# A change to a kernel

A Trainium2 kernel in raw Bass. Each change is traced through the code before it is run; then its result is given, and at the end why.

## The inputs

From the reference program:

~~~python
D_MODEL = 1024
BATCH = 1
SEQ = 256
DEPTH = 2
HEAD_DIM = 64
D_FF = 2816
MACARON_WEIGHT = 0.5
NORM_EPS = 1e-6
QBLK = 128
GATHER_QBLK = 16
NEG_INF = -1e30
FORCE_SCORE = 1e9
REL_BUCKETS = 32
REL_MAX_DIST = 1024
A_SLOT = 0
C_SLOT = 8
D_SLOT = 16
REL_SLOTS = 24
A_HEADS = 8
A_KV_HEADS = 2
A_WINDOW = 128
B_HEADS = 8
MLA_Q_RANK = 256
MLA_KV_RANK = 128
MLA_NOPE = 64
MLA_ROPE = 32
MLA_V = 64
ROPE_THETA = 10000.0
C_HEADS = 8
C_KV_HEADS = 2
CMP_BLOCK = 32
CMP_STRIDE = 16
CMP_HIDDEN = 256
SEL_BLOCK = 64
SEL_TOPK = 8
NSA_WINDOW = 256
D_HEADS = 8
MOBA_BLOCK = 256
MOBA_TOPK = 3
AB_COLS = (A_HEADS * HEAD_DIM, A_KV_HEADS * HEAD_DIM, A_KV_HEADS * HEAD_DIM, MLA_Q_RANK, MLA_KV_RANK, MLA_ROPE)
CD_COLS = (C_HEADS * HEAD_DIM,) + (C_KV_HEADS * HEAD_DIM,) * 6 + (3 * C_HEADS,) + (D_HEADS * HEAD_DIM,) * 3
AB_OUT = A_HEADS * HEAD_DIM + B_HEADS * MLA_V
CD_OUT = C_HEADS * HEAD_DIM + D_HEADS * HEAD_DIM
kernel_name = 'hybrid_swa_mla_nsa_moba_macaron'
def setup_inputs(seed: int = 0) -> dict:
    key = jax.random.key(seed)
    keys = iter(jax.random.split(key, 64))
    def normal(shape, scale):
        return scale * jax.random.normal(next(keys), shape, jnp.float32)
    def dense(fan_in, fan_out):
        return normal((fan_in, fan_out), fan_in ** -0.5)
    def gain(n):
        return 1.0 + normal((n,), 0.05)
    def add_ffn(d, prefix):
        d[prefix + '_pre'] = gain(D_MODEL)
        d[prefix + '_post'] = gain(D_MODEL)
        d[prefix + '_wg'] = dense(D_MODEL, D_FF)
        d[prefix + '_wu'] = dense(D_MODEL, D_FF)
        d[prefix + '_wd'] = dense(D_FF, D_MODEL)
    d = {}
    d['x'] = normal((BATCH, SEQ, D_MODEL), 1.0)
    d['rel_bias_table'] = normal((REL_BUCKETS, REL_SLOTS), 0.3)
    add_ffn(d, 'l0_ffn1')
    d['l0_mix_pre'] = gain(D_MODEL)
    d['l0_mix_post'] = gain(D_MODEL)
    d['l0_w_in'] = dense(D_MODEL, sum(AB_COLS))
    d['l0_sinks'] = normal((A_HEADS,), 0.5)
    d['l0_mla_q_norm'] = gain(MLA_Q_RANK)
    d['l0_mla_w_uq'] = dense(MLA_Q_RANK, B_HEADS * (MLA_NOPE + MLA_ROPE))
    d['l0_mla_kv_norm'] = gain(MLA_KV_RANK)
    d['l0_mla_w_ukv'] = dense(MLA_KV_RANK, B_HEADS * (MLA_NOPE + MLA_V))
    d['l0_w_out'] = dense(AB_OUT, D_MODEL)
    add_ffn(d, 'l0_ffn2')
    add_ffn(d, 'l1_ffn1')
    d['l1_mix_pre'] = gain(D_MODEL)
    d['l1_mix_post'] = gain(D_MODEL)
    d['l1_w_in'] = dense(D_MODEL, sum(CD_COLS))
    d['l1_nsa_pe_k'] = normal((CMP_BLOCK, HEAD_DIM), 0.3)
    d['l1_nsa_pe_v'] = normal((CMP_BLOCK, HEAD_DIM), 0.3)
    d['l1_nsa_wk1'] = dense(CMP_BLOCK * HEAD_DIM, CMP_HIDDEN)
    d['l1_nsa_wk2'] = dense(CMP_HIDDEN, HEAD_DIM)
    d['l1_nsa_wv1'] = dense(CMP_BLOCK * HEAD_DIM, CMP_HIDDEN)
    d['l1_nsa_wv2'] = dense(CMP_HIDDEN, HEAD_DIM)
    d['l1_w_out'] = dense(CD_OUT, D_MODEL)
    add_ffn(d, 'l1_ffn2')
    return d
def setup_inputs(seed=0):
    import zlib
    import numpy as np
    out = dict(_drawn_inputs(seed))
    spreads = {}
    factors = {'l0_sinks': 7.022,
     'l0_ffn2_post': 3.419,
     'l1_ffn1_post': 3.712,
     'l1_nsa_pe_k': 5.097,
     'l1_ffn2_pre': 2.966,
     'l1_ffn2_post': 4.397,
     'l1_mix_post': 3.24}
    for name, (base, spread) in spreads.items():
        noise = np.random.default_rng([zlib.crc32(name.encode()), seed]).standard_normal(out[name].shape)
        drawn = base * np.exp(spread * noise) if base else spread * noise
        out[name] = jnp.asarray(drawn.astype(out[name].dtype))
    for name, factor in factors.items():
        out[name] = (out[name] * factor).astype(out[name].dtype)
    return out
~~~

## The kernel

This version passes the check below. Parts that the changes do not touch are left out, as marked.

~~~python
import math
from contextlib import ExitStack
import numpy as np
import concourse.bass as bass
from concourse import mybir
F32 = mybir.dt.float32
F32R = mybir.dt.float32r
ALU = mybir.AluOpType
ACT = mybir.ActivationFunctionType
AX = mybir.AxisListType.X
P = 128
SEQ = 256
TILES = SEQ // P
D = 1024
KD = D // P
DFF = 2816
EPS = 1e-6
BIG = 1e30
HEAD = 64
HEADS = 8
BUCKETS, SLOTS, MAX_DIST = 32, 24, 1024
MLA_Q, MLA_KV, NOPE, ROPE = 256, 128, 64, 32
MLA_K = NOPE + ROPE
CMP_BLOCK, CMP_STRIDE, CMP_HID = 32, 16, 256
NCMP = (SEQ - CMP_BLOCK) // CMP_STRIDE + 1
CPAD = 16
CROW = 32
FB = 256
FBLOCKS = DFF // FB
FC = FB // P
PEEL = 3
MAIN = KD * 512
DOWN = FC * D
FFNS = ("l0_ffn1", "l0_ffn2", "l1_ffn1", "l1_ffn2")
STAGES = ("l0_ffn1", "l0_mix", "l0_ffn2", "l1_ffn1", "l1_mix", "l1_ffn2")
MIX0_BLOCKS = ((512, 512), (1024, 160), (0, 512))
MIX1_BLOCKS = ((512, 512), (0, 512), "l1_nsa_wk1", (1024, 280), (1304, 512), "l1_nsa_wv1", (1816, 512), (2328, 512))
def bucket_ranges():
    n = np.arange(SEQ)
    nf = np.maximum(n, 1).astype(np.float32)
    exact = BUCKETS // 2
    large = exact + (np.log(nf / np.float32(exact)) / np.float32(math.log(MAX_DIST / exact))
                     * np.float32(BUCKETS - exact)).astype(np.int32)
    bucket = np.where(n < exact, n, np.minimum(large, BUCKETS - 1))
    return [(int(b), int(np.flatnonzero(bucket == b)[0]), int(np.flatnonzero(bucket == b)[-1]))
            for b in np.unique(bucket)]
BUCKET_RANGES = bucket_ranges()
def trunk(nc, a, out):
# ... lines 49 to 56 left out
    def main_dmas(n):
        for s in STAGES:
            if s in FFNS and first_block[s] <= n < first_block[s] + FBLOCKS:
                return 0 if n < len(FIRST_PIECES) else 2
        return 2 if n == first_block["l0_mix"] + len(MIX0_BLOCKS) else 1
    def landed_value(n):
        return 16 * sum(main_dmas(m) for m in range(n % 2, n + 1, 2))
    FIRST_PIECES = (4, 2)
# ... lines 65 to 70 left out
    XT_GROUPS = ((0,), (1, 2), (3, 4), (5, 6, 7))
    TURNS = {name: i for i, name in enumerate(("norm0", "norm1", "out0", "norm2", "norm3", "norm4", "out1", "norm5"))}
# ... lines 73 to 85 left out
    OUT = {"w_in0": [4, 6, 8], "up": [12, 20], "w_in1": [24, 26, 32, 34, 36, 38]}
    ATT = {"swa": 0, "mla": 1, "slc": 2, "win": 3, "moba": 4}
    UNITS = TILES * HEADS
    OUT_BEFORE = {"swa": 0, "mla": 2, "slc0": 4, "slc": 6, "win": 8, "moba": 10, "end": 12}
    LAG_T, LAG_V = 3, 5
    G_PRE, G_Q, G_KV, G_PEK, G_PEV, G_ROWS = 0, 48, 50, 51, 67, 83
    with ExitStack() as ctx:
        def sb(name, shape, dt=F32):
            return ctx.enter_context(nc.sbuf_tensor(name, shape, dt))
        def sem(name):
            return ctx.enter_context(nc.semaphore(name))
        ps = ctx.enter_context(nc.psum_tensor("ps", [P, 8, 512], F32))
# ... lines 98 to 102 left out
        with nc.sbuf_tensor("moba_q", [P, 8, SEQ], F32) as moba_q:
# ... lines 104 to 111 left out
        with nc.sbuf_tensor("moba_k", [P, 4, SEQ], F32) as moba_k:
            pass
        ht_hi = sb("ht_hi", [P, FC, SEQ], F32R)
        ht_lo = sb("ht_lo", [P, FC, SEQ], F32R)
        bias = sb("bias", [P, 2 * HEADS, SEQ])
        with nc.sbuf_tensor("end_hi", [P, DOWN], F32R) as end_hi, nc.sbuf_tensor("end_lo", [P, DOWN], F32R) as end_lo, \
                nc.sbuf_tensor("end_ht", [P, 2, FC, SEQ], F32R) as end_ht:
# ... lines 119 to 121 left out
        probt = sb("probt", [P, 3, SEQ])
        ident = sb("ident", [P, P])
        causal = sb("causal", [P, SEQ])
        cmp_off = sb("cmp_off", [P, TILES, CPAD])
# ... lines 126 to 148 left out
        ROW = SEQ + P
        rows_dram = nc.dram_tensor("bias_rows", [SLOTS, ROW], F32, kind="Internal").ap()
# ... lines 151 to 171 left out
        def bias_of_slot(slot, keys):
            first = bias[:, slot, keys - 1:keys]
            return bass.AP(tensor=first.tensor, offset=first.offset, ap=[list(first.ap[0]), [-1, keys]])
        def score_bank(u):
            return ps[:, u % 3, :]
        def turned_bank(u):
            return ps[:, 3 + u % 3, :]
        def prob_slot(u):
            return logit[:, u % 6, :] if u % 6 < 3 else gpost[:, (u % 6 - 3) * SEQ:(u % 6 - 2) * SEQ]
        def probt_slot(u):
            return probt[:, u % 4, :] if u % 4 < 3 else gpost[:, 3 * SEQ:4 * SEQ]
# ... lines 183 to 190 left out
        main_hi, main_lo = sem("main_hi"), sem("main_lo")
        d_hi, d_lo = sem("d_hi"), sem("d_lo")
        end_ready, end_h, end_l = sem("end_ready"), sem("end_h"), sem("end_l")
        const_step, table_loaded = sem("const_step"), sem("table_loaded")
        ss_ready, ms_ready, rstd_ready = sem("ss_ready"), sem("ms_ready"), sem("rstd_ready")
        y_ready = sem("y_ready")
        y_scaled, x_new = sem("y_scaled"), sem("x_new")
        xt_ready, xt_h, xt_done = sem("xt_ready"), sem("xt_h"), sem("xt_done")
        prep_ready, prep_done = sem("prep_ready"), sem("prep_done")
        t_ready, t_hi, t_done = sem("t_ready"), sem("t_hi"), sem("t_done")
        gu_ready, silu_done, h_ready = sem("gu_ready"), sem("silu_done"), sem("h_ready")
        ht_ready, ht_h, ht_l = sem("ht_ready"), sem("ht_h"), sem("ht_l")
        rows_step = sem("rows_step")
        proj_ready, proj_out = sem("proj_ready"), sem("proj_out")
        rope_step = sem("rope_step")
        scores_ready, logits_ready, probs_ready = sem("scores_ready"), sem("logits_ready"), sem("probs_ready")
        pt_ready, pt_copied = sem("pt_ready"), sem("pt_copied")
        pv_ready, head_out, share_step = sem("pv_ready"), sem("head_out"), sem("share_step")
        sink_added, sink_done = sem("sink_added"), sem("sink_done")
        z_hi, z_lo = sem("z_hi"), sem("z_lo")
        hid_ready, hid_done, hid_turned = sem("hid_ready"), sem("hid_done"), sem("hid_turned")
        hid_summed, hid_low = sem("hid_summed"), sem("hid_low")
        hid_spread, hid_zero = sem("hid_spread"), sem("hid_zero")
        cmp_kv_ready, cmp_kv_done, vcmp_zero = sem("cmp_kv_ready"), sem("cmp_kv_done"), sem("vcmp_zero")
        cmp_s_ready, cmp_step, cmp_e, cmp_p_ready = sem("cmp_s_ready"), sem("cmp_step"), sem("cmp_e"), sem("cmp_p_ready")
# ... lines 216 to 221 left out
        N_CONST = 9
        N_SMALL = len(STAGES) + 10
        ROPE_Q, ROPE_ALL = 18, 20
        N_ROWS = len(BUCKET_RANGES) + 2
        def main_view(buf, n, k, width):
            return buf[:, n % 2, k * 512:k * 512 + width]
# ... lines 228 to 245 left out
        def y_value(s_no, t, part):
            return 4 * s_no + 2 * t + part + 1
# ... lines 248 to 257 left out
            def part(half_no):
                lo, hi = half_no * MAIN // 2, (half_no + 1) * MAIN // 2
                return lambda b: b[:, n % 2, lo:hi].rearrange("p (k c) -> p k c", c=512)[:, :, 0:width]
            return [part(0), part(1)]
        def first_piece(i):
            return lambda b: b[:, 0, i * MAIN // 4:(i + 1) * MAIN // 4]
        def z_part(i, low):
            wide = down_hi[:, 1024 * i:1024 * (i + 1)].rearrange("p (m c) -> p m c", c=64)
            return wide[:, :, 32 * low:32 * low + 2 * NCMP].rearrange("p m (g c) -> p m g c", g=2)
        def cmp_view(t):
            return hid_rows[:, t, :, :, 0:CPAD].rearrange("p g a c -> p (g a) c")
        def spread(ap, shape):
            return ap.unsqueeze(len(ap.shape)).to_broadcast(shape)
        def xt_bank(name, t, k):
            i = next(i for i, group in enumerate(XT_GROUPS) if k in group)
            at = k - XT_GROUPS[i][0]
            return ps[:, (4 if t == 0 or name.startswith("out") else 0) + i, at * P:(at + 1) * P]
        def down_part(buf, part):
            return buf[:, :].rearrange("p (c n) -> p c n", c=FC)[:, :, part * 512:part * 512 + 512]
        def t_bank(job):
            return ps[:, 6 + job % 2, 0:SEQ]
        def t_bank_two(job):
            return ps[:, 6 + job % 2, :].rearrange("p (k t) -> p k t", k=2)
        @block.sync
        def _(sp):
            def ffn_main(w, j, n):
                cols = bass.ds(j * FB, FB) if not isinstance(j, int) else slice(j * FB, (j + 1) * FB)
                dst = raw[:, n % 2, :].rearrange("p (k two c) -> p k two c", two=2, c=FB)
                early = isinstance(n, int) and n < len(FIRST_PIECES)
                size = KD // FIRST_PIECES[n] if early else KD
                for k in range(0, KD, size):
                    for i, part in enumerate(("wg", "wu")):
                        src = a[f"{w}_{part}"].rearrange("(k p) n -> p k n", p=P)[:, k:k + size, cols]
                        landed = first_landed[n][k // size] if early else main_landed[n % 2]
                        sp.dma_start(dst[:, k:k + size, i, :], src).then_inc(landed, 16)
            def ffn_down(w, j):
                rows = a[f"{w}_wd"].rearrange("(j c p) n -> j p c n", p=P, c=FC)
                src = rows[j] if isinstance(j, int) else rows[bass.ds(j, 1)].rearrange("o p c n -> (o p) c n")
                sp.dma_start(raw_down[:, :].rearrange("p (c n) -> p c n", c=FC), src).then_inc(down_landed, 16)
            def ring_wait(n):
                if n >= 2:
                    sp.wait_ge(main_lo, 2 * (n - 1))
            def down_wait(d):
                if d >= 1:
                    sp.wait_ge(d_lo, 2 * d)
            def load_x(t):
                for part in range(2):
                    cols = slice(part * 512, part * 512 + 512)
                    sp.dma_start(x[:, t, cols], a["x"][0, t * P:(t + 1) * P, cols])\
                      .then_inc(x_landed[t][part], 16)
            late_down = None
            for s_no, s in enumerate(STAGES):
# ... lines 310 to 312 left out
                if s in FFNS:
                    d0 = FFNS.index(s) * FBLOCKS
                    for j in range(PEEL):
                        ring_wait(n0 + j)
                        ffn_main(s, j, n0 + j)
# ... lines 318 to 323 left out
                        if j >= 1:
                            down_wait(d0 + j - 1)
                            ffn_down(s, j - 1)
                    with sp.Fori(0, (FBLOCKS - PEEL) // 2) as i:
                        for q in range(2):
                            j = PEEL + q
                            sp.wait_ge(main_lo, 4 * i + 2 * (n0 + j - 1))
                            ffn_main(s, 2 * i + j, n0 + j)
                            sp.wait_ge(d_lo, 4 * i + 2 * (d0 + j - 1))
                            ffn_down(s, 2 * i + (j - 1))
                    def late_down(s=s, d=d0 + FBLOCKS - 1):
                        down_wait(d)
                        ffn_down(s, FBLOCKS - 1)
# ... lines 337 to 384 left out
            def step(ins):
                steps[0] += 1
                ins.then_inc(const_step, 1)
                pool.wait_ge(const_step, steps[0])
# ... lines 389 to 417 left out
            def rope_op(ins):
                steps_rope[0] += 1
                ins.then_inc(rope_step, 1)
                pool.wait_ge(rope_step, steps_rope[0])
            def rotate(x1, x2, cos, sin, tmp):
                for i, (u, v) in enumerate(((x1, cos), (x2, sin), (x2, cos), (x1, sin))):
                    rope_op(pool.tensor_tensor(tmp[i], u, v, ALU.mult))
                rope_op(pool.tensor_tensor(x1, tmp[0], tmp[1], ALU.subtract))
                rope_op(pool.tensor_tensor(x2, tmp[2], tmp[3], ALU.add))
# ... lines 427 to 447 left out
            def zero_q(buf):
                for i in range(2):
                    pool.memset(buf[64 * (1 - i):64 * (2 - i), 4 * i:4 * i + 4, :], 0.0).then_inc(q_zeroed, 1)
                    zeroed[0] += 1
                    pool.wait_ge(q_zeroed, zeroed[0])
# ... lines 453 to 480 left out
        def _(act):
# ... lines 482 to 484 left out
            def load_table(func):
                if tables[0] > 0:
                    act.wait_ge(table_loaded, tables[0])
                act.activation(spare[:, :], ident[:, 0:1], func).then_inc(table_loaded, 1)
                tables[0] += 1
            load_table(ACT.Silu)
            def load_bias(first, count):
                src = bass.AP(tensor=rows_dram.tensor, offset=first * ROW, ap=[[1, P], [ROW, count], [1, SEQ]])
                act.dma_start(bias[:, 0:count, :], src).then_inc(bias_landed, 16)
            def load_gpost(s):
                act.dma_start(gpost[:, :], bass.AP(tensor=a[f"{s}_post"].tensor, offset=0, ap=[[0, P], [1, D]]))\
                   .then_inc(gpost_landed, 16)
            def split_main(n, g=lambda c, k: c, which=(0, 1)):
                if n >= len(FIRST_PIECES):
                    act.wait_ge(main_landed[n % 2], g(landed_value(n), 32))
                wait_block_used(act, n - 2, g)
                for i in which:
                    part = pieces(n)[i]
                    if n < len(FIRST_PIECES):
                        act.wait_ge(first_landed[n][i], 32)
                    act.activation(part(w_hi), part(raw), ACT.Copy).then_inc(main_hi, 1)
            def split_first(i):
                act.wait_ge(first_landed[0][i], 32)
                part = first_piece(i)
                act.activation(part(w_hi), part(raw), ACT.Copy).then_inc((first_hi, main_hi)[i % 2], 1)
            def turned_hi(name, t, gain=None, groups=range(len(XT_GROUPS))):
                base = TURNS[name]
                for i in groups:
                    group = XT_GROUPS[i]
                    act.wait_ge(xt_ready, 8 * base + 4 * t + i + 1)
                    for k in group:
                        kw = {} if gain is None else {"scale": gcol[:, gain + k:gain + k + 1]}
                        act.activation(xt_hi[:, k, t * P:(t + 1) * P], xt_bank(name, t, k), ACT.Copy, **kw)\
                           .then_inc(xt_h, 1)
            def x_squares(s_no, t):
                r = ss_of[rstd_base[f"pre{s_no}"] + t]
                act.activation(xn[:, t, :], x[:, t, :], ACT.Square, accum_out=sumsq[:, r:r + 1]).then_inc(ss_ready, 1)
            def first_norm():
                act.wait_ge(prep_done, 1)
                for i in range(4):
                    turned_hi("norm0", 0, gain=0, groups=((0, 1), (2,), (3,), ())[i])
                    split_first(i)
                x_squares(0, 0)
                split_main(1, which=(0,))
                turned_hi("norm0", 1, gain=0)
                x_squares(0, 1)
                load_gpost(STAGES[0])
            def y_squares(s_no, t):
                for part in range(2):
                    act.wait_ge(y_ready, y_value(s_no, t, part))
                    if t == 1:
                        act.wait_ge(y_scaled, 4 * s_no + part + 1)
                    r = ss_of[rstd_base[f"post{s_no}"] + t] + part
                    act.activation(ps[:, ((4, 7), (0, 1))[t][part], :], ps[:, 2 * t + part, :], ACT.Square,
                                   accum_out=sumsq[:, r:r + 1]).then_inc(ss_ready, 1)
# ... lines 540 to 559 left out
            def ffn(u, s_no, aside=None, later=None):
                n0, d0 = first_block[STAGES[s_no]], u * FBLOCKS
                def silu(jc, t, g):
                    act.wait_ge(gu_ready, g(2 * (d0 + jc) + t + 1, 2))
                    if d0 + jc >= 1:
                        act.wait_ge(ht_ready, g(d0 + jc, 1))
                    r = rstd_base[f"pre{s_no}"] + t
                    if isinstance(jc, int) and jc == 0:
                        act.wait_ge(rstd_ready, r + 1)
                    act.activation(h[:, t, :], ps[:, 4 + t, 0:FB], ACT.Silu, scale=rstd[:, r:r + 1]).then_inc(silu_done, 1)
                def turned_h(jc, g):
                    act.wait_ge(ht_ready, g(d0 + jc + 1, 1))
                    act.activation(ht_hi[:, :, :], ps[:, 6, :].rearrange("p (c t) -> p c t", c=FC), ACT.Copy)\
                       .then_inc(ht_h, 1)
                def turned_end(t):
                    act.wait_ge(*((end_ready, u + 1), (ht_ready, d0 + FBLOCKS))[t])
                    src = ps[:, 6, :].rearrange("p (c t) -> p c t", c=FC)[:, :, t * P:(t + 1) * P]
                    act.activation(end_ht_hi[:, :, t * P:(t + 1) * P], src, ACT.Copy).then_inc((end_h, ht_h)[t], 1)
                def down_rows(jc, part, g):
                    if part == 0:
                        act.wait_ge(down_landed, g(16 * (d0 + jc + 1), 16))
                    dst = end_hi if isinstance(jc, int) and jc == FBLOCKS - 1 else down_hi
                    act.activation(down_part(dst, part), down_part(raw_down, part), ACT.Copy).then_inc(d_hi, 1)
                def behind(jc, g):
                    turned_h(jc, g)
                    for part in range(2):
                        down_rows(jc, part, g)
                def step(jc, g, which=(0, 1)):
                    if jc >= 1:
                        behind(jc - 1, g)
                    silu(jc, 0, g)
                    split_main(n0 + jc + 1, g, which)
                    silu(jc, 1, g)
                def fixed(c, k):
                    return c
                step(0, fixed, which=(1,))
                if aside:
                    aside()
                step(1, fixed)
                if later:
                    later()
                with act.Fori(0, (FBLOCKS - PEEL) // 2) as i:
                    for q in range(2):
                        step(2 + q, lambda c, k, i=i: c + (2 * k if k != 32 else 32) * i)
                behind(FBLOCKS - 2, fixed)
                silu(FBLOCKS - 1, 0, fixed)
                if n0 + FBLOCKS < total_blocks:
                    split_main(n0 + FBLOCKS)
                turned_end(0)
                for part in range(2):
                    down_rows(FBLOCKS - 1, part, fixed)
                silu(FBLOCKS - 1, 1, fixed)
                join(s_no, lambda: turned_end(1))
            def project_out(j0, s_no, copies):
                for t in range(TILES):
                    r = rstd_base[f"pre{s_no}"] + t
                    act.wait_ge(rstd_ready, r + 1)
                    act.wait_ge(proj_ready, j0 + t + 1)
                    for dst, src in copies(t):
                        act.activation(dst, src, ACT.Copy, scale=rstd[:, r:r + 1]).then_inc(proj_out, 1)
# ... lines 620 to 633 left out
            def store_rows():
                act.wait_ge(rows_step, N_ROWS)
                act.dma_start(rows_dram[:, :], bias_rows).then_inc(rows_stored, 16)
            def load_first_bias():
                act.wait_ge(rows_stored, 16)
                load_bias(0, HEADS)
# ... lines 640 to 707 left out
            def silu_hidden(i):
                act.wait_ge(hid_summed, i + 1)
                act.activation(logit[0:2 * NCMP, i, :], logit[0:2 * NCMP, i, :], ACT.Silu).then_inc(hid_done, 1)
# ... lines 711 to 736 left out
        def _(pe):
            def mm(dst, lhs, rhs, start, stop):
                return pe.matmul(dst, lhs, rhs, start=start, stop=stop, skip_group_check=True)
            def three(dst, lhs_hi, lhs_lo, rhs_hi, rhs_lo, start, stop):
                mm(dst, lhs_hi, rhs_hi, start, False)
                mm(dst, lhs_hi, rhs_lo, False, False)
                return mm(dst, lhs_lo, rhs_hi, False, stop)
            def turn(job, parts):
                if job >= 2:
                    pe.wait_ge(t_done, job - 1)
                for dst, src in parts:
                    ins = pe.transpose(dst, src, ident[0:src.shape[0], 0:src.shape[0]])
                ins.then_inc(t_ready, 1)
            def turn_pairs(name, source, count):
                for k in range(count):
                    bank = t_bank(job_base[name] + k)
                    turn(job_base[name] + k, [(bank[:, t * P:(t + 1) * P], source(t, k)) for t in range(TILES)])
            def turn_two(job, source, rows=P):
                turn(job, [(t_bank_two(job)[0:rows, i, t * P:(t + 1) * P], source(t, i))
                           for i in range(2) for t in range(TILES)])
            def turn_four(name, at):
                for i in range(2):
                    turn_two(job_base[name] + i, lambda t, k: stage[:, t, at + (2 * i + k) * P:at + (2 * i + k + 1) * P])
            def turn_whole(src, t, name, before=lambda k: None):
                for group in XT_GROUPS:
                    before(group[-1])
                    for k in group:
                        ins = pe.transpose(xt_bank(name, t, k), src[:, t, k * P:(k + 1) * P], ident[:, :])
                    ins.then_inc(xt_ready, 1)
            def turn_x(s_no, t):
                def x_is_new(k):
                    if s_no == 0:
                        pe.wait_ge(x_landed[t][k // (KD // 2)], 16)
                    else:
                        pe.wait_ge(x_new, 4 * (s_no - 1) + 2 * t + k // (KD // 2) + 1)
                turn_whole(x, t, f"norm{s_no}", x_is_new)
            def product(n, t, width, bank, lo=None, chunks=None, midway={}):
                for k in range(KD):
                    if k in midway:
                        midway[k]()
                    if chunks is not None:
                        pe.wait_ge(xt_done, 16 * TURNS[chunks] + 8 * t + k + 1)
                    if n == 0 and k % 4 == 0:
                        pe.wait_ge(first_lo, k // 4 + 1)
                    elif n == 0 and k % 2 == 0:
                        pe.wait_ge(main_lo, k // 4 + 1)
                    elif n != 0 and k % (KD // 2) == 0:
                        half_no = k // (KD // 2)
                        pe.wait_ge(main_lo, (2 * n + 1 if lo is None else lo) + half_no)
                    ins = three(ps[:, bank, 0:width], xt_hi[:, k, t * P:(t + 1) * P], xt_lo[:, k, t * P:(t + 1) * P],
                                main_view(w_hi, n, k, width), main_view(w_lo, n, k, width), k == 0, k == KD - 1)
                return ins
            def ffn(u, s_no, aside=None):
                n0, d0 = first_block[STAGES[s_no]], u * FBLOCKS
                if s_no == 0:
                    turn_x(s_no, 0)
                    keep_busy(16)
                def gate_up(jc, g, between=None, tiles=range(TILES)):
                    n = n0 + jc
                    first = isinstance(jc, int) and jc == 0
                    for t in tiles:
                        if t == 1 and between:
                            between()
                        if d0 + jc >= 1:
                            pe.wait_ge(h_ready, g(2 * (d0 + jc - 1) + t + 1, 2))
                        product(n, t, 512, 4 + t, lo=g(2 * n + 1, 2), chunks=f"norm{s_no}" if first else None,
                                midway={KD - 1: lambda: turn_x(s_no, 1)} if first and t == 0 else {})\
                            .then_inc(gu_ready, 1)
                def turn_h(jc, g):
                    pe.wait_ge(h_ready, g(2 * (d0 + jc) + 2, 2))
                    if d0 + jc >= 1:
                        pe.wait_ge(ht_l, g(d0 + jc, 1))
                    for c in range(FC):
                        for t in range(TILES):
                            at = c * SEQ + t * P
                            ins = pe.transpose(ps[:, 6, at:at + P], h[:, t, c * P:(c + 1) * P], ident[:, :])
                    ins.then_inc(ht_ready, 1)
                def turn_end(t):
                    pe.wait_ge(h_ready, 2 * (d0 + FBLOCKS - 1) + t + 1)
                    if t == 0:
                        pe.wait_ge(ht_l, d0 + FBLOCKS - 1)
                    for c in range(FC):
                        at = c * SEQ + t * P
                        ins = pe.transpose(ps[:, 6, at:at + P], h[:, t, c * P:(c + 1) * P], ident[:, :])
                    ins.then_inc((end_ready, ht_ready)[t], 1)
                def rows_product(jc, t, part, operands):
                    hi, lo, w_down_hi, w_down_lo = operands
                    for c in range(FC):
                        cols = slice(c * D + part * 512, c * D + part * 512 + 512)
                        ins = three(ps[:, 2 * t + part, :], hi[:, c, t * P:(t + 1) * P], lo[:, c, t * P:(t + 1) * P],
                                    w_down_hi[:, cols], w_down_lo[:, cols], jc == 0 and c == 0,
                                    jc == FBLOCKS - 1 and c == FC - 1)
                    return ins
                usual, at_end = (ht_hi, ht_lo, down_hi, down_lo), (end_ht_hi, end_ht_lo, end_hi, end_lo)
                def down(jc, g, tiles=range(TILES)):
                    pe.wait_ge(ht_l, g(d0 + jc + 1, 1))
                    for part in range(2):
                        pe.wait_ge(d_lo, g(2 * (d0 + jc) + part + 1, 2))
                        for t in tiles:
                            rows_product(jc, t, part, usual)
                def down_end(t, part):
                    pe.wait_ge(*((end_l, u + 1), (ht_l, d0 + FBLOCKS))[t])
                    pe.wait_ge(d_lo, 2 * (d0 + FBLOCKS - 1) + part + 1)
                    rows_product(FBLOCKS - 1, t, part, at_end).then_inc(y_ready, 1)
                def fixed(c, k):
                    return c
                gate_up(0, fixed)
                if aside:
                    aside()
                gate_up(1, fixed, between=lambda: turn_h(0, fixed))
                down(0, fixed)
                turn_h(1, fixed)
                gate_up(2, fixed)
                down(1, fixed)
                turn_h(2, fixed)
                with pe.Fori(0, (FBLOCKS - PEEL) // 2 - 1) as i:
                    for q in range(2):
                        def looped(c, k, i=i):
                            return c + 2 * k * i
                        gate_up(PEEL + q, looped)
                        down(PEEL + q - 1, looped)
                        turn_h(PEEL + q, looped)
                gate_up(FBLOCKS - 2, fixed)
                down(FBLOCKS - 3, fixed)
                turn_h(FBLOCKS - 2, fixed)
                gate_up(FBLOCKS - 1, fixed, tiles=(0,))
                down(FBLOCKS - 2, fixed, tiles=(0,))
                turn_end(0)
                gate_up(FBLOCKS - 1, fixed, tiles=(1,))
                down_end(0, 0)
                down_end(0, 1)
                turn_end(1)
                down(FBLOCKS - 2, fixed, tiles=(1,))
                down_end(1, 0)
                if s_no + 1 < len(STAGES):
                    turn_x(s_no + 1, 0)
                down_end(1, 1)
            def project(n, job, width, bank, s_no=None, between=None):
                for t in range(TILES):
                    if t == 1 and between:
                        between()
                    ins = product(n, t, width, bank + t, chunks=None if s_no is None else f"norm{s_no}",
                                  midway={KD - 1: lambda: turn_x(s_no, 1)} if s_no is not None and t == 0 else {})
                    ins.then_inc(proj_ready, 1)
            def attention(*parts):
                base = UNITS * ATT[parts[0][0]]
                count = UNITS * len(parts)
                def scores(u):
                    _, q_of, k_of, _ = parts[(u - base) // UNITS]
                    t, hh = u % UNITS // HEADS, u % HEADS
                    if u >= 3:
                        pe.wait_ge(logits_ready, u - 2)
                    mm(score_bank(u)[:, 0:P * (t + 1)], q_of(hh)[:, t * P:(t + 1) * P], k_of(hh)[:, 0:P * (t + 1)],
                       True, True).then_inc(scores_ready, 1)
                def turn_probs(u):
                    t = u % UNITS // HEADS
                    pe.wait_ge(probs_ready, u + 1)
                    if u >= 3:
                        pe.wait_ge(pt_copied, u - 2)
                    for kt in range(t + 1):
                        ins = pe.transpose(turned_bank(u)[:, kt * P:(kt + 1) * P], prob_slot(u)[:, kt * P:(kt + 1) * P],
                                           ident[:, :])
                    ins.then_inc(pt_ready, 1)
                def values(u):
                    name, _, _, v_of = parts[(u - base) // UNITS]
                    t, hh = u % UNITS // HEADS, u % HEADS
                    pe.wait_ge(pt_copied, u + 1)
                    if hh == 0 and OUT_BEFORE[name] > 0:
                        pe.wait_ge(head_out, OUT_BEFORE[name] - 1 + t)
                    for kt in range(t + 1):
                        ins = mm(ps[:, 6 + t, hh * HEAD:(hh + 1) * HEAD], probt_slot(u)[:, kt * P:(kt + 1) * P],
                                 v_of(kt, hh), kt == 0, kt == t)
                    ins.then_inc(pv_ready, 1)
                for n in range(count + LAG_V):
# ... lines 911 to 914 left out
                    if n >= LAG_V:
                        values(base + n - LAG_V)
            def w_out(turned, n, s_no):
                turn_whole(attn, 0, turned)
                def turn_other():
                    pe.wait_ge(xt_done, 16 * TURNS[turned] + KD)
                    turn_whole(attn, 1, turned)
                aside = {(0, 0): {KD // 2: turn_other}, (1, 0): {KD - 2: lambda: turn_x(s_no + 1, 0)}}
                for t in range(TILES):
                    for part in range(2):
                        ins = product(n + part, t, 512, 2 * t + part, chunks=turned, midway=aside.get((t, part), {}))
                        ins.then_inc(y_ready, 1)
            def keep_busy(count):
                for _ in range(count):
                    pe.transpose(ps[:, 0, 0:P], ident[:, :], ident[:, :])
            pe.wait_ge(const_step, 2)
            keep_busy(8)
            pe.wait_ge(gains_landed, 16)
            pe.transpose(ps[:, 3, 0:8], grows0, ident[0:8, 0:8]).then_inc(prep_ready, 1)
            def turn_small():
                pe.wait_ge(const_step, N_CONST)
                pe.wait_ge(small_landed, 16 * N_SMALL)
                pe.transpose(ps[:, 7, 0:G_ROWS], grows[:, :], ident[0:G_ROWS, 0:G_ROWS])
                pe.transpose(ps[0:SLOTS, 7, P:P + BUCKETS], table[:, :], ident[0:BUCKETS, 0:BUCKETS])\
                    .then_inc(prep_ready, 1)
            ffn(0, 0, turn_small)
# ... lines 941 to 943 left out
            def turn_k_and_latents():
                pe.wait_ge(proj_out, OUT["w_in0"][0])
                turn_pairs("ka", lambda t, k: stage[:, t, 768:768 + P], 1)
                pe.wait_ge(proj_out, OUT["w_in0"][1])
                turn_pairs("lat", lambda t, k: stage[:, t, k * P:(k + 1) * P] if k < 2 else latent[:, t, 0:P], 3)
            project(n0 + 2, 4, 512, 0, between=turn_k_and_latents)
            pe.wait_ge(proj_out, OUT["w_in0"][2])
            turn_four("qa", 256)
# ... lines 952 to 974 left out
            for i, src in enumerate((mla_q, mla_k)):
# ... lines 976 to 978 left out
                for hh in range(0, HEADS, 2):
                    if i == 0 and hh == 0:
                        pe.wait_ge(head_out, OUT_BEFORE["mla"])
                    turn_two(job_base["mla"] + (HEADS * i + hh) // 2, lambda t, k: src[:, t, hh + k, :], rows=MLA_K)
            pe.wait_ge(t_done, job_base["mla"] + 8)
            attention(("mla", lambda hh: mla_qt[0:MLA_K, hh, :], lambda hh: mla_kt[0:MLA_K, hh, :],
# ... lines 985 to 992 left out
            def turn_compressed_inputs():
                pe.wait_ge(proj_out, OUT["w_in1"][0])
                turn_pairs("kvc", lambda t, k: stage[:, t, 512 + k * P:512 + (k + 1) * P], 2)
                turn_pairs("ks", lambda t, k: stage[:, t, 768:768 + P], 1)
            project(n0 + 1, j0 + 2, 512, 2, between=turn_compressed_inputs)
            def hidden(i, n, bank):
                pe.wait_ge(z_lo, i + 1)
                for m in range(16):
                    if m % 8 == 0:
                        pe.wait_ge(main_lo, 2 * n + 1 + m // 8)
                    both = down_hi[:, 1024 * i + 64 * m:1024 * i + 64 * (m + 1)]
                    cols = slice(m * CMP_HID, (m + 1) * CMP_HID)
                    mm(ps[0:64, bank, 0:CMP_HID], both, w_hi[:, n % 2, cols], m == 0, False)
                    ins = mm(ps[0:64, bank, 0:CMP_HID], both, w_lo[:, n % 2, cols], False, m == 15)
                ins.then_inc(hid_ready, 1)
            hidden(0, n0 + 2, 0)
            def turn_q():
                pe.wait_ge(proj_out, OUT["w_in1"][1])
                turn_four("qc", 0)
            project(n0 + 3, j0 + 4, 280, 4, between=turn_q)
            def turn_hidden(i, bank):
                pe.wait_ge(hid_done, i + 1)
                for c in range(2):
                    ins = pe.transpose(ps[:, bank, c * 2 * NCMP:(c + 1) * 2 * NCMP],
                                       logit[0:2 * NCMP, i, c * P:(c + 1) * P], ident[0:2 * NCMP, 0:2 * NCMP])
                ins.then_inc(hid_turned, 1)
            def turn_window_keys_and_hidden():
                pe.wait_ge(proj_out, OUT["w_in1"][2])
                turn_pairs("kw", lambda t, k: stage[:, t, 896:1024], 1)
                turn_hidden(0, 1)
            project(n0 + 4, j0 + 6, 512, 2, between=turn_window_keys_and_hidden)
            pe.wait_ge(hid_spread, 1)
            for c in range(2):
# ... lines 1026 to 1029 left out
            def compressed_scores_and_hidden():
                pe.wait_ge(cmp_kv_done, 2)
                for t in range(TILES):
                    for hh in range(HEADS):
                        ins = mm(ps[:, t, hh * CPAD:(hh + 1) * CPAD], qk[:, hh, t * P:(t + 1) * P], kcmp, True, True)
                    ins.then_inc(cmp_s_ready, 1)
                turn_hidden(1, 7)
            project(n0 + 6, j0 + 8, 512, 4, between=compressed_scores_and_hidden)
            pe.wait_ge(hid_spread, 5)
            for g in range(2):
# ... lines 1040 to 1043 left out
            def turn_compressed_probs_and_q():
                for t in range(TILES):
                    pe.wait_ge(cmp_p_ready, t + 1)
                    for g in range(2):
                        ins = pe.transpose(ps[:, t, g * P:(g + 1) * P],
                                           hid_rows[:, t, g, :, :].rearrange("p a c -> p (a c)"), ident[:, :])
                    ins.then_inc(cmp_t_ready, 1)
                pe.wait_ge(cmp_kv_done, 6)
                turn_four("qd", 0)
            pe.wait_ge(proj_out, OUT["w_in1"][3])
            project(n0 + 7, j0 + 10, 512, 2, between=turn_compressed_probs_and_q)
            pe.wait_ge(proj_out, OUT["w_in1"][4])
            for t in range(TILES):
# ... lines 1057 to 1075 left out
        def _(dve):
            outs = [0]
            shares = [0]
            def split_main(n, hi=None, which=(0, 1)):
                for i in which:
                    part = pieces(n)[i]
                    dve.wait_ge(main_hi, (2 * n + 1 if hi is None else hi) + i)
                    dve.tensor_tensor(part(w_lo), part(raw), part(w_hi).bitcast(F32), ALU.subtract).then_inc(main_lo, 1)
# ... lines 1084 to 1096 left out
            def turned_plain(name, count, dst, scale=1.0):
                for k in range(count):
                    job = job_base[name] + k
                    dve.wait_ge(t_ready, job + 1)
                    dve.tensor_scalar(dst(k), t_bank(job), scale, None, ALU.mult).then_inc(t_done, 1)
            def turned_q(name, half_of, slots_of):
                for i in range(2):
                    job = job_base[name] + i
                    dve.wait_ge(t_ready, job + 1)
                    for par in range(2):
                        rows = slice(64 * half_of(i, par), 64 * half_of(i, par) + 64)
                        ins = dve.tensor_scalar(slots_of(i, par)[rows, :, :], t_bank_two(job)[64 * par:64 * par + 64, :, :],
                                                scale_a, None, ALU.mult)
                    ins.then_inc(t_done, 1)
            def turned_by_group(name):
                heads = qk[:, 0:HEADS, :].rearrange("p (i k par) c -> p i par k c", i=2, par=2)
                turned_q(name, lambda i, par: i, lambda i, par: heads[:, i, par, :, :])
            def pre_norm(s_no, t):
                turned_lo(f"norm{s_no}", t, gain=8 * s_no)
            def y_scale(s_no, t):
                weight = (0.5 if STAGES[s_no] in FFNS else 1.0) * D ** 0.5
                r = rstd_base[f"post{s_no}"]
                if t == 0:
                    dve.wait_ge(gpost_landed, 16 * (s_no + 1))
                for part in range(2):
                    cols = slice(part * 512, part * 512 + 512)
                    dve.wait_ge(ss_ready, ss_of[r + t] + part + 1)
                    dve.scalar_tensor_tensor(xn[:, t, cols], ps[:, 2 * t + part, :], weight, gpost[:, cols],
                                             ALU.mult, ALU.mult).then_inc(y_scaled, 1)
            def x_update(s_no, t):
                r = rstd_base[f"post{s_no}"]
                dve.wait_ge(rstd_ready, r + t + 1)
                for part in range(2):
                    cols = slice(part * 512, part * 512 + 512)
                    dve.wait_ge(y_scaled, 4 * s_no + 2 * t + part + 1)
                    dve.scalar_tensor_tensor(x[:, t, cols], xn[:, t, cols], rstd[:, r + t:r + t + 1], x[:, t, cols],
                                             ALU.mult, ALU.add).then_inc(x_new, 1)
# ... lines 1134 to 1143 left out
                y_scale(s_no, 1)
                x_update(s_no, 1)
                if more:
                    pre_norm(s_no + 1, 1)
                    split_main(first_block[STAGES[s_no + 1]] + 1, which=(0,))
            def ffn(u, s_no, aside=None):
                n0, d0 = first_block[STAGES[s_no]], u * FBLOCKS
                def mul(jc, t, g):
                    dve.wait_ge(silu_done, g(2 * (d0 + jc) + t + 1, 2))
                    r = rstd_base[f"pre{s_no}"] + t
                    dve.scalar_tensor_tensor(h[:, t, :], ps[:, 4 + t, FB:2 * FB], rstd[:, r:r + 1], h[:, t, :],
                                             ALU.mult, ALU.mult).then_inc(h_ready, 1)
                def turned_h(jc, g):
                    dve.wait_ge(ht_h, g(d0 + jc + 1, 1))
                    dve.tensor_tensor(ht_lo[:, :, :], ps[:, 6, :].rearrange("p (c t) -> p c t", c=FC),
                                      ht_hi[:, :, :].bitcast(F32), ALU.subtract).then_inc(ht_l, 1)
                def turned_end(t):
                    dve.wait_ge(*((end_h, u + 1), (ht_h, d0 + FBLOCKS))[t])
                    cols = slice(t * P, (t + 1) * P)
                    src = ps[:, 6, :].rearrange("p (c t) -> p c t", c=FC)[:, :, cols]
                    dve.tensor_tensor(end_ht_lo[:, :, cols], src, end_ht_hi[:, :, cols].bitcast(F32), ALU.subtract)\
                       .then_inc((end_l, ht_l)[t], 1)
                def down_rows(jc, part, g):
                    dve.wait_ge(d_hi, g(2 * (d0 + jc) + part + 1, 2))
                    at_end = isinstance(jc, int) and jc == FBLOCKS - 1
                    hi, lo = (end_hi, end_lo) if at_end else (down_hi, down_lo)
                    dve.tensor_tensor(down_part(lo, part), down_part(raw_down, part), down_part(hi, part).bitcast(F32),
                                      ALU.subtract).then_inc(d_lo, 1)
                def behind(jc, g):
                    turned_h(jc, g)
                    for part in range(2):
                        down_rows(jc, part, g)
                def step(jc, g, which=(0, 1)):
                    if jc >= 1:
                        behind(jc - 1, g)
                    mul(jc, 0, g)
                    split_main(n0 + jc + 1, g(2 * (n0 + jc + 1) + 1, 2), which)
                    mul(jc, 1, g)
                def fixed(c, k):
                    return c
                step(0, fixed, which=(1,))
                if aside:
                    aside()
                step(1, fixed)
                with dve.Fori(0, (FBLOCKS - PEEL) // 2) as i:
                    for q in range(2):
                        step(2 + q, lambda c, k, i=i: c + 2 * k * i)
                behind(FBLOCKS - 2, fixed)
                mul(FBLOCKS - 1, 0, fixed)
                if n0 + FBLOCKS < total_blocks:
                    split_main(n0 + FBLOCKS)
                turned_end(0)
                for part in range(2):
                    down_rows(FBLOCKS - 1, part, fixed)
                mul(FBLOCKS - 1, 1, fixed)
                join(s_no, lambda: turned_end(1))
            def link(ins):
                shares[0] += 1
                ins.then_inc(share_step, 1)
                dve.wait_ge(share_step, shares[0])
# ... lines 1204 to 1221 left out
                def copy(u):
                    keys = P * (u % UNITS // HEADS + 1)
                    dve.wait_ge(pt_ready, u + 1)
                    if u >= 4:
                        dve.wait_ge(pv_ready, u - 3)
                    dve.tensor_copy(probt_slot(u)[:, 0:keys], turned_bank(u)[:, 0:keys]).then_inc(pt_copied, 1)
# ... lines 1228 to 1237 left out
            def head_bank(t):
                return ps[:, 6 + t, :].rearrange("p (h d) -> p h d", h=HEADS)
# ... lines 1240 to 1341 left out
            def sum_hidden(i, bank):
                dve.wait_ge(hid_ready, i + 1)
                dve.tensor_copy(logit[0:2 * NCMP, 2, :], ps[32:32 + 2 * NCMP, bank, 0:CMP_HID]).then_inc(hid_low, 1)
                dve.wait_ge(hid_low, i + 1)
                dve.tensor_tensor(logit[0:2 * NCMP, i, :], ps[0:2 * NCMP, bank, 0:CMP_HID], logit[0:2 * NCMP, 2, :],
                                  ALU.add).then_inc(hid_summed, 1)
# ... lines 1348 to 1358 left out
            for g in range(2):
                rows = slice(64 * g, 64 * g + 64)
                dve.tensor_copy(kcmp[rows, 0:NCMP], ps[rows, 0, g * NCMP:(g + 1) * NCMP]).then_inc(cmp_kv_done, 1)
            split_main(n0 + 6)
            sum_hidden(1, 6)
            split_main(n0 + 7)
            dve.wait_ge(hid_turned, 2)
            for c in range(2):
                for g in range(2):
                    at = (2 * c + g) * NCMP
                    dve.tensor_copy(hid_rows[:, c, g, :, 0:NCMP],
                                    ps[:, 7, at:at + NCMP].unsqueeze(1).to_broadcast([P, 4, NCMP])).then_inc(hid_spread, 1)
            dve.wait_ge(cmp_kv_ready, 2)
            dve.wait_ge(vcmp_zero, 1)
# ... lines 1373 to 1426 left out
def rope_tables():
    inv = (np.float32(10000.0) ** (-np.arange(0, ROPE, 2, dtype=np.float32) / np.float32(ROPE))).astype(np.float32)
    angle = np.arange(SEQ, dtype=np.float32)[:, None] * inv[None, :]
    return np.concatenate([np.cos(angle), np.sin(angle)], axis=1).astype(np.float32)
_INS = ["x", "rel_bias_table"]
# ... lines 1432 to 1437 left out
def kernel(**inputs):
# ... lines 1439 to 1444 left out
    for name, value in given.items():
        arrays[f"in_{name}"] = value
        args[name] = nc.dram_tensor(f"in_{name}", value.shape, mybir.dt.from_np(value.dtype), kind="ExternalInput").ap()
    out = nc.dram_tensor("out_0", (1, SEQ, D), F32, kind="ExternalOutput").ap()
# ... lines 1449 to 1452 left out
~~~

## The check

Each version is built for the chip and then run in the instruction-level simulator with its race detector on. The run must end, and the outputs must be finite and agree with the reference within bounds. A version can fail by a data race, a semaphore race, a deadlock, NaN or inf, wrong values, a read of memory that it has not written, or a refusal by the build. The simulator fills memory that was never written with NaN and refuses most reads of bytes that still belong to an earlier tile. The race detector takes semaphore waits and drains, with what follows from them, as order. Queue order serves between TensorE's matmuls and transposes, except in the row-tile case below; on another engine it does not order a compute instruction's write after an earlier compute instruction's read, whatever the distance. It also counts as data races, when nothing orders them, two engines on one PSUM bank and 32-partition quadrant, reads included; two matmuls from different row tiles of one tiling mode into one bank and quadrant; and two Pool instructions in which different Q7 cores both read or both write the same 16 partitions, the cores being counted from each operand's start partition. A wait on an engine's compute instruction covers its earlier compute instructions. Most reads of SBUF or PSUM bytes last written under another tensor's name are refused, padding included.

## Change 1, to the kernel above

~~~diff
--- before.py
+++ after.py
@@ -200,6 +200,7 @@
         t_ready, t_hi, t_done = sem("t_ready"), sem("t_hi"), sem("t_done")
         gu_ready, silu_done, h_ready = sem("gu_ready"), sem("silu_done"), sem("h_ready")
         ht_ready, ht_h, ht_l = sem("ht_ready"), sem("ht_h"), sem("ht_l")
+        down_used = sem("down_used")
         rows_step = sem("rows_step")
         proj_ready, proj_out = sem("proj_ready"), sem("proj_out")
         rope_step = sem("rope_step")
@@ -569,6 +570,8 @@
                     act.activation(h[:, t, :], ps[:, 4 + t, 0:FB], ACT.Silu, scale=rstd[:, r:r + 1]).then_inc(silu_done, 1)
                 def turned_h(jc, g):
                     act.wait_ge(ht_ready, g(d0 + jc + 1, 1))
+                    if u * (FBLOCKS - 1) + jc >= 1:
+                        act.wait_ge(down_used, g(u * (FBLOCKS - 1) + jc, 1))
                     act.activation(ht_hi[:, :, :], ps[:, 6, :].rearrange("p (c t) -> p c t", c=FC), ACT.Copy)\
                        .then_inc(ht_h, 1)
                 def turned_end(t):
@@ -802,15 +805,6 @@
                         product(n, t, 512, 4 + t, lo=g(2 * n + 1, 2), chunks=f"norm{s_no}" if first else None,
                                 midway={KD - 1: lambda: turn_x(s_no, 1)} if first and t == 0 else {})\
                             .then_inc(gu_ready, 1)
-                def turn_h(jc, g):
-                    pe.wait_ge(h_ready, g(2 * (d0 + jc) + 2, 2))
-                    if d0 + jc >= 1:
-                        pe.wait_ge(ht_l, g(d0 + jc, 1))
-                    for c in range(FC):
-                        for t in range(TILES):
-                            at = c * SEQ + t * P
-                            ins = pe.transpose(ps[:, 6, at:at + P], h[:, t, c * P:(c + 1) * P], ident[:, :])
-                    ins.then_inc(ht_ready, 1)
                 def turn_end(t):
                     pe.wait_ge(h_ready, 2 * (d0 + FBLOCKS - 1) + t + 1)
                     if t == 0:
@@ -833,7 +827,9 @@
                     for part in range(2):
                         pe.wait_ge(d_lo, g(2 * (d0 + jc) + part + 1, 2))
                         for t in tiles:
-                            rows_product(jc, t, part, usual)
+                            ins = rows_product(jc, t, part, usual)
+                    if TILES - 1 in tiles:
+                        ins.then_inc(down_used, 1)
                 def down_end(t, part):
                     pe.wait_ge(*((end_l, u + 1), (ht_l, d0 + FBLOCKS))[t])
                     pe.wait_ge(d_lo, 2 * (d0 + FBLOCKS - 1) + part + 1)
@@ -843,22 +839,18 @@
                 gate_up(0, fixed)
                 if aside:
                     aside()
-                gate_up(1, fixed, between=lambda: turn_h(0, fixed))
+                gate_up(1, fixed)
                 down(0, fixed)
-                turn_h(1, fixed)
                 gate_up(2, fixed)
                 down(1, fixed)
-                turn_h(2, fixed)
                 with pe.Fori(0, (FBLOCKS - PEEL) // 2 - 1) as i:
                     for q in range(2):
                         def looped(c, k, i=i):
                             return c + 2 * k * i
                         gate_up(PEEL + q, looped)
                         down(PEEL + q - 1, looped)
-                        turn_h(PEEL + q, looped)
                 gate_up(FBLOCKS - 2, fixed)
                 down(FBLOCKS - 3, fixed)
-                turn_h(FBLOCKS - 2, fixed)
                 gate_up(FBLOCKS - 1, fixed, tiles=(0,))
                 down(FBLOCKS - 2, fixed, tiles=(0,))
                 turn_end(0)
@@ -1153,6 +1145,17 @@
                     r = rstd_base[f"pre{s_no}"] + t
                     dve.scalar_tensor_tensor(h[:, t, :], ps[:, 4 + t, FB:2 * FB], rstd[:, r:r + 1], h[:, t, :],
                                              ALU.mult, ALU.mult).then_inc(h_ready, 1)
+                def turn_h(jc, g):
+                    dve.wait_ge(h_ready, g(2 * (d0 + jc) + 2, 2))
+                    if d0 + jc >= 1:
+                        dve.wait_ge(ht_l, g(d0 + jc, 1))
+                    turned = ps[:, 6, :].rearrange("p (c t r) -> p t c r", c=FC, t=TILES)
+                    rows = h[:, :, :].rearrange("p t (c r) -> p t c r", c=FC)
+                    for q in range(4):
+                        for b in range(4):
+                            ins = dve.transpose(turned[32 * b:32 * b + 32, :, :, 32 * q:32 * q + 32],
+                                                rows[32 * q:32 * q + 32, :, :, 32 * b:32 * b + 32])
+                    ins.then_inc(ht_ready, 1)
                 def turned_h(jc, g):
                     dve.wait_ge(ht_h, g(d0 + jc + 1, 1))
                     dve.tensor_tensor(ht_lo[:, :, :], ps[:, 6, :].rearrange("p (c t) -> p c t", c=FC),
@@ -1179,6 +1182,7 @@
                     mul(jc, 0, g)
                     split_main(n0 + jc + 1, g(2 * (n0 + jc + 1) + 1, 2), which)
                     mul(jc, 1, g)
+                    turn_h(jc, g)
                 def fixed(c, k):
                     return c
                 step(0, fixed, which=(1,))
~~~

### Trace

1. The hunks in order:
 - A new semaphore `down_used`.
 - ACT `turned_h` gains a wait on `down_used` before writing `ht_hi`.
 - PE `turn_h` is deleted (it read `h`, wrote bank 6, incremented `ht_ready`).
 - PE `down` increments `down_used` on its last matmul when tile 1 is among `tiles`.
 - Five PE calls of `turn_h` go, one of them the `between=` of `gate_up(1)`.
 - DVE gains `turn_h`: 16 `dve.transpose` instructions from `h` into bank 6, incrementing `ht_ready`.
 - DVE `step` calls it after `mul(jc, 1, g)`.

2. Does the block transpose give the same layout? `turned` splits 512 columns as c=2, t=2, r=128 and views them as p, t, c, r. `rows` views h's 256 columns as c=2, r=128. Each instruction has source and destination [32, 2, 2, 32]: four 32x32 blocks, streamed in t, c order on both sides. Element (32b+i, t, c, 32q+j) receives h[32q+j, t, c*128+32b+i]. The deleted code put h[r, t, c*128+p] at column c*256+t*128+r of partition p, which is the same. The q, b loops cover all 16 pairs, so every byte of bank 6 is written before `turned_h` reads it.

3. Are the operands legal? The Trainium skill on VectorE says its transpose works on independent 32x32 blocks, and here every block is one whole 32x32. The output is 4-byte fp32 in `ps`, which the PSUM rules permit VectorE to write. Partitions are stepped by dim 0 only, and three free dims fit the 4-D layout. There is one SBUF input, so the two-input quadrant hang does not arise. The skill does not say how the builder treats a multi-dimensional transpose operand, so a small doubt about refusal remains.

4. Do the DVE loop counts match? FBLOCKS = 11, and DVE runs `step(0)`, `step(1)`, then four trips of two, jc = 2..9. That makes ten `ht_ready` increments per FFN, and PE `turn_end(1)` adds the eleventh. Looped waits: `h_ready` g(2*(d0+2+q)+2, 2) adds 4i, right for two blocks; `ht_l` adds 2i. Middle trip i=1, q=0: jc=4, waits h_ready 2*d0+10 and ht_l d0+4. Both match block 4. Last trip i=3, q=1: jc=9, waits h_ready 2*d0+20 and ht_l d0+9.

5. Can two incrementers of `ht_ready` make a semaphore race? ACT `silu(10, 0)` waits `ht_ready` d0+10, so all ten DVE increments precede it. PE `turn_end(1)` waits `h_ready` for `mul(10, 1)`, which follows that silu, so PE's increment is ordered after them. The next FFN's DVE increments follow DVE `turned_end(1)`, which waits `ht_h` d0+11. ACT posts that only after `act.wait_ge(... (ht_ready, d0 + FBLOCKS))`. The increments form one ordered sequence.

6. `down_used` counts. PE runs `down(0)`, `down(1)`, three trips of two (jc 2..7), `down(8)`, then `down(9)` in halves. The tile-0 half does not increment; the tile-1 half does. Total ten per FFN, equal to FBLOCKS-1. ACT `turned_h(jc)` waits u*10+jc, that is down(0..jc-1) of this FFN and all of the previous ones. In ACT's loop, `behind` passes jc=1+q, and k=1 adds 2i: i=0 waits u*10+1 and u*10+2; i=3, q=1 waits u*10+8. Then `behind(9)` waits u*10+9, which is down(8). Block 0 with u=0 skips the wait, with nothing to wait for. A single engine increments, in order.

7. The deleted PE waits were `h_ready` (2*(d0+jc)+2) and `ht_l` (d0+jc). The old `ht_ready` also told ACT that `down(jc-1)` had finished reading `ht_hi`, `ht_lo`, `down_hi` and `down_lo`. Does anything lose cover? `ht_hi` is guarded by `down_used` directly. `ht_lo` follows, as DVE waits `ht_h`. `down_rows` comes after `turned_h` on ACT, so `down_hi` follows the same wait, and `down_lo` follows `d_hi`. PE's `gate_up` keeps its own `h_ready` wait and `down` its own `ht_l` wait. The body of `wait_block_used` is left out, so its semaphore cannot be read here; `gu_ready` increments are unchanged.

8. Is `h` safe? The transposes read after waiting `h_ready` for both muls, so the read-after-write on DVE has a semaphore. The next writer, `silu(jc+1, 0)`, waits `ht_ready` d0+jc+1, carried by the last of the sixteen; a wait on it covers the earlier fifteen. `mul(jc+1, 0)` waits for that silu. PE `turn_end` reads `h` with its waits unchanged.

9. Is bank 6 shared at once? `turn_h(jc)` waits ht_l d0+jc, so DVE's `turned_h(jc-1)` read has ended, and that read waited for ACT's read through `ht_h`. `turn_end(0)` on PE waits ht_l d0+10, so the last DVE-filled content has been read. The sixteen writes themselves touch disjoint bytes from one engine.

10. Block 0 of an FFN needs more care: PE's `turn_x` put tile 0 of the norm in banks 4..7, with chunks 3 and 4 in bank 6. Could ACT or DVE still be reading them? `product` for the first block waits `xt_done` for every k, then posts `gu_ready`, then silu, mul and `h_ready`; DVE `turn_h(0)` waits on that. (`turned_lo` is left out; `xt_done` is already what PE relies on.) Attention and w_out accesses to bank 6 come earlier in PE's order or before the same chain. `turn_x(s_no, 1)` uses banks 0..3, and `turn_small` uses bank 7. At the end, `turn_x(s_no + 1, 0)` follows `down_end(1, 0)`, which waits ht_l d0+11.

11. Buffers aliased with `ht_hi`, such as `moba_k`: after a mix stage the `down_used` value u*10 is old, so does it protect against attention reads? Not by itself. But ACT also waits `ht_ready` from DVE `turn_h(0)`, whose `h_ready` descends from `gu_ready`, which PE posts after all attention. The order holds.

12. Deadlock: at DVE `step(jc)`, `turned_h(jc-1)` needs ACT's `ht_h`, which needs `turn_h(jc-1)` (done in the prior step) and `down(jc-2)`. PE reaches `down(jc-2)` after `gate_up(jc-1)`, which needs step jc-2 only; `down(jc-2)` needs `ht_l` d0+jc-1 and `d_lo` from the start of step jc-1. All are behind DVE already. At the tail, `down(9, tiles=(0,))` needs ht_l d0+10 from `behind(9)`, whose ACT side needs down(8), issued before `gate_up(10, tiles=(0,))`. The second half of down(9) is waited for only in the next FFN. No cycle appears.

13. Weighing: no certain fault was found. The riskiest new access is ACT's rewrite of `ht_hi` against PE's `down(jc-1)`, closed by `act.wait_ge(down_used, g(u * (FBLOCKS - 1) + jc, 1))`. The residual risks are builder limits on the transpose operand and the unseen `wait_block_used`. The forecast is a pass.

Verdict before the run: it passes the check (chance of passing: 80 in 100).

### Result

The version passed the check.

## Why change 1 passed

A near version failed with a data race:

~~~text
RaceCondition: Single-core race (core 0)
WRITE(ht_hi) without proper synchronization with prior op READ(ht_hi) which is PE instruction #153, but this WRITE is only synchronized with PE instructions through #139.
Prior Instruction I-1874 :  PE Matmult out=[dt.float32@ps_set+512:[[4096, 128], [1, 512]]] in=[dt.float32r@down_lo_set+512:[[2048, 128], [1, 512]], dt.float32r@ht_hi_set:[[512, 128], [1, 128]]] start_tensor_calc=False stop_tensor_calc=False tile_size=(128, 128) tile_position=(0, 0) 
[cut]
~~~

From that version to this one:

~~~diff
--- before.py
+++ after.py
@@ -201,4 +201,5 @@
         gu_ready, silu_done, h_ready = sem("gu_ready"), sem("silu_done"), sem("h_ready")
         ht_ready, ht_h, ht_l = sem("ht_ready"), sem("ht_h"), sem("ht_l")
+        down_used = sem("down_used")
         rows_step = sem("rows_step")
         proj_ready, proj_out = sem("proj_ready"), sem("proj_out")
@@ -570,4 +571,6 @@
                 def turned_h(jc, g):
                     act.wait_ge(ht_ready, g(d0 + jc + 1, 1))
+                    if u * (FBLOCKS - 1) + jc >= 1:
+                        act.wait_ge(down_used, g(u * (FBLOCKS - 1) + jc, 1))
                     act.activation(ht_hi[:, :, :], ps[:, 6, :].rearrange("p (c t) -> p c t", c=FC), ACT.Copy)\
                        .then_inc(ht_h, 1)
@@ -825,5 +828,7 @@
                         pe.wait_ge(d_lo, g(2 * (d0 + jc) + part + 1, 2))
                         for t in tiles:
-                            rows_product(jc, t, part, usual)
+                            ins = rows_product(jc, t, part, usual)
+                    if TILES - 1 in tiles:
+                        ins.then_inc(down_used, 1)
                 def down_end(t, part):
                     pe.wait_ge(*((end_l, u + 1), (ht_l, d0 + FBLOCKS))[t])
~~~

Moving the turn of `h` from PE to DVE removes a hidden order. In the old PE queue `turn_h(jc)` came after `down(jc - 1)`, so ACT's wait on `ht_ready` also covered the matmuls reading `ht_hi`. After the move `ht_ready` comes from DVE, whose chain `h_ready`, `silu_done`, `gu_ready` reaches back only to `gate_up(jc)`, and PE issues `down(jc - 1)` after that.

The near version shows the gap. Its message names a write to `ht_hi` against PE #153, ordered only through #139. Counting the printed TensorE instructions gives 8+1+8+16+24+8+24+2+48 = 139 to the end of `gate_up(1, fixed)`. The fourteenth instruction of `down(0, fixed)` is then #153: the second matmul of part 1, tile 0, which matches `ps_set+512`, `down_lo_set+512` and `ht_hi_set`. The write is likely ACT's `turned_h(1)`.

This version adds `act.wait_ge(down_used, g(u * (FBLOCKS - 1) + jc, 1))`, fed by `ins.then_inc(down_used, 1)` on the last matmul of each `down` holding tile 1: ten per FFN. ACT's write then follows `down(jc - 1)`. `ht_lo`, `down_hi` and `down_lo` follow through `ht_h`, ACT's order and `d_hi`. The deciding rule, that a compute instruction's rewrite must be ordered after another engine's earlier read by a wait or a drain, or what follows from them, comes from the check and the message.

On a chip. No chip run of this version is shown, and a pass in the simulator leaves that open.

The trace in hindsight. The forecast was right. Steps 6 and 7 decided it: the ten `down_used` increments and the values u*10+1, u*10+8 and u*10+9 recount correctly, and step 7 found the order the old `ht_ready` had carried. Step 12 is false in "The second half of down(9) is waited for only in the next FFN": that holds for `down_used` alone, since `y_squares` also waits `y_ready`, which `down_end(1, 0)` posts later on PE; the lack of a cycle stands. The pass settles step 3's doubt about the transpose operands for the builder and simulator. Steps 7 and 10 left `wait_block_used` and `turned_lo` unread; the run raised nothing there.

To carry over. When a producer moves off the engine whose queue also held a buffer's readers, check what its old semaphore proved about those readers, and look for a new wait that covers them, counted through every loop trip.
